# A change to a kernel

A Trainium2 kernel in raw Bass. Each change is traced through the code before it is run; then its result is given, and at the end why.

## The inputs

From the reference program:

~~~python
D_MODEL = 1024
BATCH = 1
SEQ = 128
DEPTH = 1
DEC_BATCH = 1
DEC_SEQ = 512
PAST_LEN = 128
GRID_W = 64
Q_BLOCK = 128
RMS_EPS = 1e-6
ROPE_THETA = 10000.0
N_MOD = 6
H_A = 8
KV_A = 2
HD_A = 128
H_B = 8
Q_LORA = 256
KV_LORA = 128
NOPE_B = 128
ROPE_B = 64
VD_B = 128
N_EXPERTS = 64
TOP_K = 8
N_GROUPS = 8
TOPK_GROUPS = 4
D_EXPERT = 256
D_SHARED = 256
ROUTED_SCALE = 2.5
EXPERT_BLOCK = 128
IN_SIZES = (H_A * HD_A, KV_A * HD_A, KV_A * HD_A, Q_LORA, KV_LORA, ROPE_B, D_MODEL, D_MODEL)
D_IN = H_A * HD_A + 2 * KV_A * HD_A + Q_LORA + KV_LORA + ROPE_B + 2 * D_MODEL
kernel_name = 'hybrid_gqa_mla_moe_diffusion_step'
~~~

The reference program's inputs, by name, type and shape:

~~~text
x_prompt: float32 [1, 128, 1024]
x_sample: float32 [1, 512, 1024]
c: float32 [1, 1024]
cache_gqa_k: float32 [1, 1, 2, 128, 128]
cache_gqa_v: float32 [1, 1, 2, 128, 128]
cache_mla_ckv: float32 [1, 1, 128, 128]
cache_mla_krope: float32 [1, 1, 128, 64]
c_ctx: float32 [1024]
w_mod: float32 [1, 1024, 6144]
b_mod: float32 [1, 6144]
norm1_g: float32 [1, 1024]
norm2_g: float32 [1, 1024]
w_in: float32 [1, 1024, 4032]
gqa_qn: float32 [1, 128]
gqa_kn: float32 [1, 128]
mla_qa_g: float32 [1, 256]
mla_kva_g: float32 [1, 128]
w_qb: float32 [1, 256, 1536]
w_kvb: float32 [1, 128, 2048]
mla_qn_nope: float32 [1, 128]
mla_qn_rope: float32 [1, 64]
mla_kn_nope: float32 [1, 128]
mla_kn_rope: float32 [1, 64]
w_oa: float32 [1, 1024, 1024]
w_ob: float32 [1, 1024, 1024]
w_out: float32 [1, 1024, 1024]
w_router: float32 [1, 1024, 64]
router_bias: float32 [1, 64]
w_e1: float32 [1, 64, 1024, 256]
w_e3: float32 [1, 64, 1024, 256]
w_e2: float32 [1, 64, 256, 1024]
w_s1: float32 [1, 1024, 256]
w_s3: float32 [1, 1024, 256]
w_s2: float32 [1, 256, 1024]
~~~

## The kernel

This version passes the check below. Parts that the changes do not touch are left out, as marked.

~~~python
from contextlib import ExitStack
import numpy as np
import concourse.bass as bass
from concourse import mybir
F32 = mybir.dt.float32
F32R = mybir.dt.float32r
I32 = mybir.dt.int32
ALU = mybir.AluOpType
ACT = mybir.ActivationFunctionType
AX_X = mybir.AxisListType.X
P = 128
D = 1024
SEQ, LAT, PAST = 128, 512, 128
TOK = SEQ + LAT
NT = TOK // P
KT = D // P
GRID_W = 64
EPS = 1e-6
THETA = 10000.0
N_MOD = 6
HA, KVA, HD = 8, 2, 128
HB, QL, KVL, NOPE, ROPE, VD = 8, 256, 128, 128, 64, 128
KEYS = TOK + PAST
NK = KEYS // P
NE, TOPK, NG, TOPG = 64, 8, 8, 4
FE = 256
ROUTED_SCALE = 2.5
BIG = 1e30
OVF = TOK * TOPK // P
NBLK = NE + OVF
RING = 4
C_QA, C_KA, C_VA = 0, 1024, 1280
C_CQ, C_CKV, C_KR = 1536, 1792, 1920
C_GA, C_GB = 1984, 3008
ZN = C_GA - C_KA
Z_K, Z_V, Z_CQ, Z_CKV, Z_KR = 0, 256, 512, 768, 896
# ... lines 37 to 41 left out
    def at(self, off, *shape, rows=P):
        n = int(np.prod(shape))
        t, base = (self.tensors[0], 0) if off < self.border else (self.tensors[1], self.border)
        v = t[0:rows, off - base:off - base + n]
        if len(shape) == 2:
            v = v.rearrange("p (a b) -> p a b", a=shape[0])
        if len(shape) == 3:
            v = v.rearrange("p (a b c) -> p a b c", a=shape[0], b=shape[1])
        return v
# ... lines 51 to 54 left out
def build(nc, I, O, S, ctx):
    def sb(name, shape, dt=F32):
        return ctx.enter_context(nc.sbuf_tensor(name, shape, dt))
    def sem(name):
        return ctx.enter_context(nc.semaphore(name))
    M_H, M_OA, M_OB, M_R, M_SC, M_TB = 0, 5120, 10240, 15360, 31744, 40320
    M_END = M_TB + 9728
    mem_at = -(-nc.sbuf_base // 32) * 32
    mem = Mem(sb("mem_h", [P, M_OA]), sb("mem", [P, M_END - M_OA]), M_OA)
# ... lines 64 to 71 left out
    psum = ctx.enter_context(nc.psum_tensor("psum", [P, 4096], F32))
    def bank(b, n=1):
        return psum[:, b * 512:(b + n) * 512]
# ... lines 75 to 91 left out
    SCALE_A = float(HD) ** -0.5
    SCALE_B = float(NOPE + ROPE) ** -0.5
# ... lines 94 to 126 left out
        def __init__(self, eng, s, n=0):
# ... lines 128 to 169 left out
        def _(pool):
            pool.memset(nhalf[:, :], -0.5).then_inc(s_p, 1)
            pool.memset(invlen[:, 0:2], 1.0 / HD).then_inc(s_p, 1)
            pool.memset(invlen[:, 2:3], 1.0 / QL).then_inc(s_p, 1)
            pool.memset(invlen[:, 3:4], 1.0 / KVL).then_inc(s_p, 1)
            pool.memset(invlen[:, 4:5], 1.0 / ROPE).then_inc(s_p, 1)
            pool.wait_ge(s_sqx, NT)
            pool.wait_ge(s_p, 5)
            pool.tensor_scalar(ss, ss, 1.0 / D, EPS, ALU.mult, ALU.add).then_inc(s_p, 1)
            pool.wait_ge(s_p, 6)
            pool.tensor_tensor(rstd, ss, nhalf[:, 0:NT], ALU.pow).then_inc(s_rstd, 1)
# ... lines 181 to 264 left out
    wkvb_at = -(-nc.sbuf_base // 32) * 32
# ... lines 266 to 299 left out
        def _(sp):
            for g in range(KVA):
                sp.dma_start(cache[:, g * HD:(g + 1) * HD], I["cache_gqa_k"][0, 0, g]).then_inc(s_cache, 16)
                sp.dma_start(vA[:, 1, g, :], I["cache_gqa_v"][0, 0, g]).then_inc(s_vc, 16)
            sp.dma_start(cache[:, 256:384], I["cache_mla_ckv"][0, 0]).then_inc(s_cache, 16)
            sp.dma_start(cache[:, 384:448], I["cache_mla_krope"][0, 0]).then_inc(s_cache, 16)
            sp.dma_start(kgB, I["mla_kva_g"].to_broadcast([P, KVL])).then_inc(s_cache, 16)
            sp.dma_start(wq, w_in_v[:, :, C_QA:C_KA]).then_inc(s_wq, 16)
            sp.dma_start(wkvb, I["w_kvb"][0]).then_inc(s_wkvb, 16)
            sp.wait_ge(s_zn, 1)
            for g in range(KVA):
                sp.dma_start(O["gk"][0, 0, g], zn[0][:, Z_K + g * HD:Z_K + (g + 1) * HD]).then_inc(s_out, 16)
                sp.dma_start(O["gv"][0, 0, g], vA[:, 0, g, :]).then_inc(s_out, 16)
            sp.dma_start(O["ckv"][0, 0], zn[0][:, Z_CKV:Z_CKV + KVL]).then_inc(s_out, 16)
            sp.dma_start(O["kr"][0, 0], zn[0][:, Z_KR:Z_KR + ROPE]).then_inc(s_out, 16)
            sp.wait_ge(s_out, 16 * 6)
# ... lines 316 to 379 left out
        def _(pool):
            for t in range(NT):
                pool.wait_ge(s_zm, t + 1)
                pool.tensor_scalar(ss, ss, EPS, None, ALU.add).then_inc(s_p2, 1)
                pool.wait_ge(s_p2, t + 1)
                pool.tensor_tensor(rstd, ss, nhalf[:, 0:5], ALU.pow).then_inc(s_zr, 1)
# ... lines 386 to 465 left out
    MODS = 4
# ... lines 467 to 470 left out
    PROJECT = ((0, 1), (2, 3), (4,), (), ())
    s_mrow = sem("s_mrow")
    KEY_TILES = [2, 3, 4, 5, 1]
# ... lines 474 to 478 left out
    def attend(kind, oT, kT_of, v_of):
# ... lines 480 to 482 left out
        s = {n: nc.alloc_semaphore(name=f"s_{kind}_{n}") for n in names}
        nh = HA
        NS = 2 if mla else 1
# ... lines 486 to 488 left out
                def _(sp):
                    for q, w, c in ((0, w_in_v, C_GA), (1, w_oa_v, 0)):
                        sp.dma_start(wraw[0][:, q], w[:, :, c:c + P]).then_inc(s_mwf, 16)
            else:
                @block.sync
                def _(sp):
                    sp.dma_start(modrow, I["b_mod"][:, 2 * D:6 * D].to_broadcast([2, MODS * D])).then_inc(s["br"], 16)
                    sp.dma_start(gainrow, I["norm2_g"].to_broadcast([2, D])).then_inc(s["br"], 16)
                    sp.dma_start(wmh, w_mod_v[:, :, 2 * D:2 * D + 512]).then_inc(s["wm"], 16)
                    with sp.Fori(1, nh) as h:
                        sp.wait_ge(s["M"], h)
                        sp.dma_start(wmh, w_mod_v[:, :, bass.ds(h * 512 + 2 * D, 512)]).then_inc(s["wm"], 16)
                    sp.wait_ge(s["mr"], 1)
                    sp.dma_start(S["mod_rows"].rearrange("(v y) d -> y v d", y=2),
                                 modrow.rearrange("y (v d) -> y v d", v=MODS)).then_inc(s_mrow, 16)
                    sp.wait_ge(s_mrow, 16)
# ... lines 505 to 545 left out
                def values(h, t):
                    pe.wait_ge(s["TeV"], NT * h + t + 1)
                    if t == 0:
                        pe.wait_ge(s["vh"], h + 1)
                        if not mla:
                            pe.wait_ge(s["Me"], h + 1)
                        pe.matmul(pC, vh[:, 0, :], pTc, start=True, stop=True).then_inc(s["C"], 1)
                        return
                    pe.wait_ge(s["TeA"], (NT - 1) * h + t)
                    if t == 1:
                        pe.wait_ge(s["Oe"], h + 1)
                    for j, kt in enumerate(KEY_TILES):
                        mm = pe.matmul(pO[:, (t - 1) * P:t * P], vh[:, kt, :], pT[:, j, (t - 1) * P:t * P],
                                       start=(j == 0), stop=(j == 4))
                    if t == NT - 1:
                        mm.then_inc(s["O"], 1)
# ... lines 562 to 646 left out
            def _(pool):
                ns = NT * NS
                def prep(h):
                    pool.wait_ge(s["ms"], h + 1)
                    pool.tensor_tensor(hrs[:, 0:ns], hss[:, 0:ns], nhalf[:, 0:ns], ALU.pow).then_inc(s["rs"], 1)
                def copy_v(h):
                    pool.tensor_copy(vh, v_of(h)).then_inc(s["vh"], 1)
                prep(0)
                copy_v(0)
                with pool.Fori(0, nh - 1) as h:
                    prep(h + 1)
                    pool.wait_ge(s["O"], h + 1)
                    copy_v(h + 1)
# ... lines 660 to 771 left out
    kss = [small[:, 100 + 6 * b:106 + 6 * b] for b in range(2)]
    krs = [small[:, 112 + 6 * b:118 + 6 * b] for b in range(2)]
    names = ("kv", "sq", "ss", "ms", "rs", "kn", "v", "T", "e")
    sk = {n: sem(f"s_k_{n}") for n in names}
    KV = NOPE + VD
    pKV = [psum[:, 1536 * b:1536 * (b + 1)].rearrange("p (k c) -> p k c", c=KV) for b in range(2)]
    pKT = psum[:, 3072:3072 + KEYS]
    with nc.Block() as block:
        @block.sync
        def _(sp):
            sp.dma_start(wqb, I["w_qb"][0].rearrange("(k p) n -> p k n", p=P)).then_inc(s_wqb, 16)
        @block.tensor
        def _(pe):
            pe.wait_ge(s_wkvb, 16)
            def expand(h, b, first=False):
                if not first:
                    pe.wait_ge(sk["v"], h)
                for kt in range(NK):
                    mm = pe.matmul(pKV[b][:, kt, :], ckvT[:, kt * P:(kt + 1) * P], wkvb[:, bass.ds(h * KV, KV)],
# ... lines 791 to 811 left out
        def _(act):
            def squares(h, b):
                act.wait_ge(sk["kv"], h + 1)
                act.activation(kz[b].rearrange("p (k d) -> p k d", k=NK), pKV[b][:, :, 0:NOPE], ACT.Square)\
                   .then_inc(sk["sq"], 1)
            def take_v(h, b):
                act.wait_ge(sk["kn"], h + 1)
                act.activation(vB[:, :, bass.ds(h, 1), :].rearrange("p k a d -> p k (a d)"), pKV[b][:, :, NOPE:KV],
                               ACT.Copy).then_inc(sk["v"], 1)
            act.sem_inc(sk["v"], 1)
            squares(0, 0)
            with act.Fori(0, HB // 2 - 1) as i:
                for b in range(2):
                    squares(2 * i + b + 1, 1 - b)
                    take_v(2 * i + b, b)
            squares(HB - 1, 1)
            take_v(HB - 2, 0)
            take_v(HB - 1, 1)
        @block.gpsimd
        def _(pool):
            with pool.Fori(0, HB // 2) as i:
                for b in range(2):
                    pool.wait_ge(sk["ms"], 2 * i + b + 1)
                    pool.tensor_tensor(krs[b], kss[b], nhalf[:, 0:NK], ALU.pow).then_inc(sk["rs"], 1)
# ... lines 836 to 866 left out
    HALF = TOK // 2
    def parts(name, byte):
        return nc.alloc_sbuf_tensor_at(name, [P, KT, TOK], F32R, offset=byte)
    def wparts(name, byte):
        return nc.alloc_sbuf_tensor_at(name, [P, 2, KT, P], F32R, offset=byte)
    hHi, hLo = parts("h_hi", mem_at + 4 * M_R), parts("h_lo", mem_at + 4 * M_H)
# ... lines 873 to 880 left out
    s_mw = [sem(f"s_mw{b}") for b in range(2)]
    s_wout = sem("s_wout")
    names = ("wh", "wl", "xh", "xl", "g", "mm", "sig", "x", "m")
    sg = {n: sem(f"s_g_{n}") for n in names}
    with nc.Block() as block:
        def over_chunks(eng, do):
            for phase in range(2):
                do(phase, 8 * phase, 0, 0)
                do(phase, 8 * phase + 1, 1, 1)
                with eng.Fori(1, KT // 2) as i:
                    for b in range(2):
                        do(phase, 2 * i + 8 * phase + b, 2 * i + b, b)
        @block.sync
        def _(sp):
            def load(phase, c, j, b):
                if isinstance(c, int) and c == 0:
                    return
                if not (isinstance(c, int) and c == 1):
                    sp.wait_ge(sg["mm"], c - 1)
                for q, (w, o) in enumerate((((w_in_v, C_GA), (w_oa_v, 0)), ((w_in_v, C_GB), (w_ob_v, 0)))[phase]):
                    sp.dma_start(wraw[b][:, q], w[:, :, bass.ds(j * P + o, P)]).then_inc(s_mw[b], 16)
                if isinstance(c, int) and c == 1:
                    sp.dma_start(wout, I["w_out"][0].rearrange("(k p) n -> p k n", p=P)).then_inc(s_wout, 16)
            over_chunks(sp, load)
        @block.tensor
        def _(pe):
            def chunk(phase, c, j, b):
                if not (isinstance(c, int) and c < 2):
                    pe.wait_ge(sg["m"], 2 * c - 2)
                for q, (hi, lo) in enumerate((((hHi, hLo), (oAHi, oALo)), ((hHi, hLo), (oBHi, oBLo)))[phase]):
                    pe.wait_ge(sg["wl"], 2 * c + q + 1)
                    for f in range(2):
                        cols_ = slice(f * HALF, (f + 1) * HALF)
                        out = bank(4 * b + 2 * q + f)[:, 0:HALF]
                        for k in range(KT):
                            if isinstance(c, int) and j == 0 and f == 0 and (phase == 0 or q == 1):
                                pe.wait_ge(sg["xl"], 8 * (q + phase) + k + 1)
                            pe.matmul(out, whi[b][:, q, k, :], hi[:, k, cols_], start=(k == 0), stop=False)
                            pe.matmul(out, whi[b][:, q, k, :], lo[:, k, cols_], start=False, stop=False)
                            mm = pe.matmul(out, wlo[b][:, q, k, :], hi[:, k, cols_], start=False,
                                           stop=(k == KT - 1))
                    mm.then_inc(sg["g" if q == 0 else "mm"], 1)
            over_chunks(pe, chunk)
# ... lines 924 to 962 left out
        def _(pool):
            def weights_lo(phase, c, j, b):
                for q in range(2):
                    pool.wait_ge(sg["wh"], 2 * c + q + 1)
                    pool.tensor_tensor(wlo[b][:, q, :, :], wraw[b][:, q], whi[b][:, q, :, :].bitcast(F32),
                                       ALU.subtract).then_inc(sg["wl"], 1)
            over_chunks(pool, weights_lo)
        @block.vector
        def _(dve):
            def rows_lo(n, hi, lo, raw):
                for k in range(KT):
                    dve.wait_ge(sg["xh"], 8 * n + k + 1)
                    dve.tensor_tensor(lo[:, k, :], raw[:, k, :], hi[:, k, :].bitcast(F32), ALU.subtract).then_inc(sg["xl"], 1)
            def combine(phase, c, j, b):
                if isinstance(c, int) and c == 0:
                    rows_lo(0, hHi, hLo, hT)
                    rows_lo(1, oAHi, oALo, oA)
                if isinstance(c, int) and c == 8:
                    rows_lo(2, oBHi, oBLo, oB)
                dve.wait_ge(sg["sig"], c + 1)
                dve.wait_ge(sg["mm"], c + 1)
                for f in range(2):
                    m = mT[:, bass.ds(j, 1), f * HALF:(f + 1) * HALF].rearrange("p a t -> p (a t)")
                    y = bank(4 * b + 2 + f)[:, 0:HALF]
                    if phase == 0:
                        dve.tensor_tensor(m, sig[f], y, ALU.mult).then_inc(sg["m"], 1)
                    else:
                        dve.tensor_tensor(part[f], sig[f], y, ALU.mult).then_inc(sg["x"], 1)
                if phase == 1:
                    dve.wait_ge(sg["x"], 2 * c - 14)
                    for f in range(2):
                        m = mT[:, bass.ds(j, 1), f * HALF:(f + 1) * HALF].rearrange("p a t -> p (a t)")
                        dve.tensor_tensor(m, m, part[f], ALU.add).then_inc(sg["m"], 1)
            over_chunks(dve, combine)
    modb = mem.at(M_OA, 8, D)
    h2T = hT
    x1 = mem.at(M_TB, NT, D)
    xres = [mem.at(M_TB + 5120 + 1024 * b, D) for b in range(2)]
    h2 = mem.at(M_TB + 7168, D)
# ... lines 1002 to 1018 left out
    tabs = mem.at(M_TB + 9288, NBLK + RING, 4).bitcast(I32)
    w13 = [mem.at(M_R + 6144 * ((u + 1) % RING), 2, KT, FE) for u in range(RING)]
    w2 = [mem.at(M_R + 6144 * ((u + 1) % RING) + 4096, 2, D) for u in range(RING)]
    SH = RING - 1
# ... lines 1023 to 1141 left out
        def _(act):
            for t in range(NT):
                act.wait_ge(sr["x"], 2 * t + 2)
                if t >= 1:
                    act.wait_ge(sr["hp"], t)
                    act.wait_ge(s_hp, 16 * t)
                act.activation(h2p, x1[:, t, :], ACT.Square, accum_out=RS1).then_inc(sr["sq"], 1)
                act.wait_ge(sr["h"], 2 * t + 2)
                act.activation(h2p.rearrange("q (k p) -> q k p", k=KT), h2.rearrange("q (p k) -> q k p", k=KT),
                               ACT.Copy).then_inc(sr["hp"], 1)
                act.wait_ge(sr["T"], t + 1)
                act.activation(h2T[:, 4:8, t * P:(t + 1) * P], bank(5).rearrange("p (k t) -> p k t", k=4), ACT.Copy)\
                   .then_inc(sr["teA"], 1)
                act.wait_ge(sr["lg"], t + 1)
                act.activation(sc[:, t, :], bank(6)[:, t * NE:(t + 1) * NE], ACT.Sigmoid).then_inc(sr["sc"], 1)
        @block.gpsimd
        def _(pool):
            for t in range(NT):
                pool.wait_ge(sr["sq"], t + 1)
                pool.tensor_scalar(RS1, RS1, 1.0 / D, EPS, ALU.mult, ALU.add).then_inc(sr["ms"], 1)
                pool.wait_ge(sr["ms"], t + 1)
                pool.tensor_tensor(RS2, RS1, nhalf[:, 0:1], ALU.pow).then_inc(sr["rs"], 1)
# ... lines 1164 to 1192 left out
    B0 = M_TB + 5120
    hs = mem.at(B0, FE)
    gg = mem.at(B0 + 256, FE)
    gT = mem.at(B0 + 512, 2, P)
# ... lines 1197 to 1212 left out
    s_acc = sem("s_acc")
# ... lines 1214 to 1223 left out
    s_w13 = [sem(f"s_w13_{u}") for u in range(RING)]
    s_w2 = [sem(f"s_w2_{u}") for u in range(RING)]
    w13_src = [I[n][0].rearrange("e (p k) n -> p e k n", k=KT) for n in ("w_e1", "w_e3")]
    w2_src = I["w_e2"][0].rearrange("e (f p) n -> p e f n", p=P)
    def load_w13(sp, n, u):
        for a in range(2):
            sp.dma_start(w13[u][:, a], w13_src[a][:, bass.ds(n, 1)].rearrange("p e k n -> p (e k) n"))\
              .then_inc(s_w13[u], 16)
    def load_w2(sp, n, u):
        sp.dma_start(w2[u], w2_src[:, bass.ds(n, 1)].rearrange("p e f n -> p (e f) n")).then_inc(s_w2[u], 16)
    xg = [mem.at(B0 + 768 + 1024 * b, D) for b in range(2)]
    xT = mem.at(B0 + 2816, KT, P)
    yb = [mem.at(M_OB + 2560 + 1024 * b, D) for b in range(2)]
    held = sb("held", [1, 2])
    gi = [sb(f"gi{b}", [P, 1], I32) for b in range(2)]
    si = sb("si", [P, 1], I32)
    names = ("gi", "si", "Tx", "xeV", "xeA", "u", "sl", "g", "Th", "te", "y", "yV", "yA", "z")
    se = {n: sem(f"s_e_{n}") for n in names}
    s_xg = [sem(f"s_xg{b}") for b in range(2)]
    s_sc = sem("s_sc")
    pX, pH, pG, pY = psum[:, 0:1024], bank(2), bank(3), psum[:, 2048:3072]
    def wslot(tab, n, w):
        return tab[:, bass.ds(n, 1), w:w + 1].rearrange("p n w -> p (n w)")
    with nc.Block() as block:
        @block.sync
        def _(sp):
            for u in range(SH):
                load_w13(sp, u, u)
                load_w2(sp, u, u)
            for t in range(NT - 1):
                sp.wait_ge(sh["ye"], t + 1)
                sp.dma_start(S["sums"][t * P:(t + 1) * P, :], ysh[:, t, :]).then_inc(s_acc, 16)
            sp.wait_ge(s_tsc, 16 * NT * TOPK)
            sp.dma_start(tabs[:, 0:NBLK, :], S["slots"].rearrange("(p n) w -> p n w", n=NBLK)).then_inc(s_tab, 16)
            sp.wait_ge(sh["ye"], NT)
            sp.dma_start(S["sums"][(NT - 1) * P:NT * P, :], ysh[:, NT - 1, :]).then_inc(s_acc, 16)
        @block.tensor
        def _(pe):
# ... lines 1262 to 1305 left out
        def _(act):
            def silu(t):
                act.wait_ge(sh["h"], t + 1)
                act.activation(hs, up_bank(t)[:, 0:FE], ACT.Silu).then_inc(sh["si"], 1)
            silu(0)
            for t in range(NT):
                act.wait_ge(sh["T"], t + 1)
                act.activation(gT.rearrange("p f t -> p (f t)"), bank(1)[:, 0:256], ACT.Copy).then_inc(sh["te"], 1)
                if t + 1 < NT:
                    act.wait_ge(sh["g"], t + 1)
                    silu(t + 1)
                act.wait_ge(sh["y"], t + 1)
                act.activation(ysh[:, t, :], bank(2, 2), ACT.Copy).then_inc(sh["ye"], 1)
        @block.gpsimd
        def _(pool):
            pool.wait_ge(s_tin, 16)
            for n in range(NT * TOPK):
                if n % TOPK == 0:
                    pool.wait_ge(s_k8, 2 * (n // TOPK + 1))
                pool.indirect_dma_start(out=S["slots"], out_offset=bass.IndirectOffsetOnAxis(ap=kidx[:, n:n + 1], axis=0),
                                        in_=recs[:, n, :], in_offset=None,
                                        bounds_check=P * NBLK - 1, oob_is_err=False).then_inc(s_tsc, 16)
            pool.wait_ge(s_tab, 16)
            pool.wait_ge(s_hp, 16 * NT)
            pool.wait_ge(se["z"], 2)
            for n in range(2):
                pool.tensor_copy(gi[n][:, :], wslot(tabs, n, 0)).then_inc(se["gi"], 1)
                pool.wait_ge(se["gi"], n + 1)
                pool.indirect_dma_start(out=xg[n], out_offset=None, in_=S["h2"],
                                        in_offset=bass.IndirectOffsetOnAxis(ap=gi[n][:, 0:1], axis=0),
                                        bounds_check=TOK - 1, oob_is_err=False).then_inc(s_xg[n], 16)
        @block.vector
        def _(dve):
            def product(t):
                dve.wait_ge(sh["si"], t + 1)
                if t >= 1:
                    dve.wait_ge(sh["T"], t)
                dve.tensor_tensor(gg, hs, up_bank(t)[:, FE:2 * FE], ALU.mult).then_inc(sh["g"], 1)
            chain = Chain(dve, s_rv)
            dve.wait_ge(s_hp, 16 * NT)
            select(dve, NT - 1)
            product(0)
            dve.wait_ge(s_cnt, 1)
# ... lines 1349 to 1388 left out
                    dve.tensor_scalar(ecol, ecol, float(NE - 1), None, ALU.min).then_inc(s_ec, 1)
                    chain(dve.tensor_scalar(nblk[:, :], oend[0:1, NE - 1:NE], float(NE), None, ALU.add))
            dve.wait_ge(s_k8, 2 * NT)
            for b in range(2):
                dve.memset(xg[b], 0.0).then_inc(se["z"], 1)
            dve.wait_ge(s_er, 1)
            chain(dve.tensor_copy(ove[:, :], bank(7)[0:1, 0:P]))
            for t in range(2, NT):
                product(t)
    with nc.Block() as block:
        def run(eng, step, total=None):
            for u in range(RING):
                step(u, 0, u, lambda k, u=u: None if u >= k else False)
            with eng.Fori(1, NE // RING) as i:
                for u in range(RING):
                    step(RING * i + u, i, u, lambda k: None)
            nb = eng.value_load(nblk[0:1, 0:1], min_val=NE, max_val=NBLK)
            with eng.Fori(NE // RING, NBLK // RING + 1) as i:
                with eng.If(RING * i - 3 < nb):
                    for u in range(RING):
                        n = RING * i + u
                        step(n, i, u, lambda k, n=n: n - k < nb)
            return nb
        def due(eng, cond, what):
            if cond is None:
                what()
            elif cond is not False:
                with eng.If(cond):
                    what()
        @block.sync
        def _(sp):
            def step(n, u):
                if not (isinstance(n, int) and n < SH):
                    if not (isinstance(n, int) and n < RING):
                        sp.wait_ge(se["u"], n - RING + 1)
                    load_w13(sp, n, u)
                if not (isinstance(n, int) and n <= SH):
                    if not (isinstance(n, int) and n <= RING):
                        sp.wait_ge(se["y"], n - RING)
                    load_w2(sp, n - 1, (u - 1) % RING)
# ... lines 1429 to 1450 left out
        @block.gpsimd
        def _(pool):
            pool.wait_ge(s_acc, 16 * NT)
            def hold(pool, c=0):
                pool.tensor_tensor(held[:, c:c + 1], nhalf[0:1, 0:1], nhalf[0:1, 0:1], ALU.add)
            def step(n, i, u, guard):
                first = isinstance(n, int)
                def gather():
                    if first and u < 2:
                        return
                    pool.wait_ge(se["Tx"], n - 1)
                    pool.tensor_copy(gi[u % 2][:, :], wslot(tabs, n, 0)).then_inc(se["gi"], 1)
                    pool.wait_ge(se["gi"], n + 1)
                    hold(pool)
                    pool.indirect_dma_start(out=xg[u % 2], out_offset=None, in_=S["h2"],
                                            in_offset=bass.IndirectOffsetOnAxis(ap=gi[u % 2][:, 0:1], axis=0),
                                            bounds_check=TOK - 1, oob_is_err=False).then_inc(s_xg[u % 2], 16)
                def scatter():
                    m = n - 3
                    if not (first and u == 3):
                        pool.wait_ge(s_sc, 16 * m)
                        hold(pool, 1)
                    pool.tensor_copy(si[:, :], wslot(tabs, m, 0)).then_inc(se["si"], 1)
                    pool.wait_ge(se["si"], m + 1)
                    pool.wait_ge(se["yV"], m + 1)
                    pool.wait_ge(se["yA"], m + 1)
                    hold(pool)
                    pool.indirect_dma_start(out=S["sums"], out_offset=bass.IndirectOffsetOnAxis(ap=si[:, 0:1], axis=0),
                                            in_=yb[(u - 3) % 2], in_offset=None, compute_op=ALU.add,
                                            bounds_check=TOK - 1, oob_is_err=False).then_inc(s_sc, 16)
                due(pool, guard(0), gather)
                due(pool, guard(3), scatter)
            nb = run(pool, step)
            pool.wait_ge(s_sc, nb * 16)
        @block.tensor
        def _(pe):
            def step(n, i, u, guard):
                def turn_x():
                    pe.wait_ge(s_xg[u % 2], 32 * i + 16 * (u // 2 + 1))
                    for k in range(KT):
                        tr = pe.transpose(pX[:, k * P:(k + 1) * P], xg[u % 2][:, k * P:(k + 1) * P], ident[:, :])
                    tr.then_inc(se["Tx"], 1)
                def down():
                    v = (u - 2) % RING
                    pe.wait_ge(se["te"], n - 1)
                    pe.wait_ge(s_w2[v], 16 * (i + 1 if u >= 2 else i))
                    if not (isinstance(n, int) and u == 2):
                        pe.wait_ge(se["yV"], n - 2)
                        pe.wait_ge(se["yA"], n - 2)
                    for c in range(2):
                        for f in range(2):
                            mm = pe.matmul(pY[:, c * 512:(c + 1) * 512], gT[:, f, :],
                                           w2[v][:, f, c * 512:(c + 1) * 512], start=(f == 0), stop=(f == 1))
                    mm.then_inc(se["y"], 1)
                def turn_g():
                    pe.wait_ge(se["g"], n)
                    for f in range(2):
                        tr = pe.transpose(pG[:, f * P:(f + 1) * P], gg[:, f * P:(f + 1) * P], ident[:, :])
                    tr.then_inc(se["Th"], 1)
                def up():
                    pe.wait_ge(se["xeV"], n + 1)
                    pe.wait_ge(se["xeA"], n + 1)
                    pe.wait_ge(s_w13[u], 32 * (i + 1))
                    for k in range(KT):
                        mm = pe.matmul(pH.rearrange("p (a n) -> p a n", a=2), xT[:, k, :], w13[u][:, :, k, :],
                                       start=(k == 0), stop=(k == KT - 1))
                    mm.then_inc(se["u"], 1)
                due(pe, guard(0), turn_x)
                due(pe, guard(2), down)
                due(pe, guard(1), turn_g)
                due(pe, guard(0), up)
            run(pe, step)
        @block.scalar
        def _(act):
            def step(n, i, u, guard):
                def take_x():
                    act.wait_ge(se["Tx"], n + 1)
                    act.activation(xT[:, 4:8, :].rearrange("p k t -> p (k t)"), pX[:, 512:1024], ACT.Copy)\
                       .then_inc(se["xeA"], 1)
                def take_y():
                    m = n - 2
                    act.wait_ge(se["y"], m + 1)
                    if not (isinstance(n, int) and m < 2):
                        act.wait_ge(s_sc, 16 * (m - 1))
                    act.activation(yb[u % 2][:, 512:1024], pY[:, 512:1024], ACT.Copy,
                                   scale=wslot(tabs, m, 2).bitcast(F32)).then_inc(se["yA"], 1)
                def silu():
                    act.wait_ge(se["u"], n + 1)
                    if not (isinstance(n, int) and u == 0):
                        act.wait_ge(se["g"], n)
                    act.activation(hs, pH[:, 0:FE], ACT.Silu).then_inc(se["sl"], 1)
                due(act, guard(0), take_x)
                due(act, guard(2), take_y)
                due(act, guard(0), silu)
            run(act, step)
        @block.vector
        def _(dve):
            def step(n, i, u, guard):
                def take_x():
                    dve.wait_ge(se["Tx"], n + 1)
                    dve.tensor_copy(xT[:, 0:4, :].rearrange("p k t -> p (k t)"), pX[:, 0:512]).then_inc(se["xeV"], 1)
                def take_y():
                    m = n - 2
                    dve.wait_ge(se["y"], m + 1)
                    if not (isinstance(n, int) and m < 2):
                        dve.wait_ge(s_sc, 16 * (m - 1))
                    dve.tensor_scalar(yb[u % 2][:, 0:512], pY[:, 0:512], wslot(tabs, m, 2).bitcast(F32), None,
                                      ALU.mult).then_inc(se["yV"], 1)
                def take_g():
                    dve.wait_ge(se["Th"], n)
                    dve.tensor_copy(gT.rearrange("p f t -> p (f t)"), pG[:, 0:256]).then_inc(se["te"], 1)
                def product():
                    dve.wait_ge(se["sl"], n + 1)
                    dve.tensor_tensor(gg, hs, pH[:, FE:2 * FE], ALU.mult).then_inc(se["g"], 1)
                due(dve, guard(0), take_x)
                due(dve, guard(2), take_y)
                due(dve, guard(1), take_g)
                due(dve, guard(0), product)
            run(dve, step)
    yt = mem.at(M_R, NT, D)
    s_yt = [sem(f"s_yt{t}") for t in range(NT)]
    s_cb = sem("s_cb")
    s_cc = sem("s_cc")
    s_fin = sem("s_fin")
    with nc.Block() as block:
        @block.sync
        def _(sp):
            for t in range(NT):
                sp.dma_start(yt[:, t, :], S["sums"][t * P:(t + 1) * P, :]).then_inc(s_yt[t], 16)
        @block.scalar
        def _(act):
            for t in range(NT):
                act.wait_ge(s_cc, t + 1)
                dst = O["yp"][0] if t == 0 else O["ys"][0, (t - 1) * P:t * P, :]
                act.dma_start(dst, yt[:, t, :]).then_inc(s_fin, 16)
            act.wait_ge(s_fin, 16 * NT)
        @block.vector
        def _(dve):
            for t in range(NT):
                r = yt[:, t, :]
                dve.wait_ge(s_yt[t], 16)
                dve.tensor_tensor(r, r, g2b[:, min(t, 1), :], ALU.mult).then_inc(s_cb, 1)
                dve.wait_ge(s_cb, t + 1)
                dve.tensor_tensor(r, r, x1[:, t, :], ALU.add).then_inc(s_cc, 1)
def rope_tables(width):
    t = np.arange(LAT)
    axis = width // 2
# ... lines 1598 to 1627 left out
_INS = ["x_prompt", "x_sample", "c", "cache_gqa_k", "cache_gqa_v", "cache_mla_ckv", "cache_mla_krope", "c_ctx",
# ... lines 1629 to 1631 left out
_OUTS = [("yp", (1, SEQ, D)), ("ys", (1, LAT, D)), ("gk", (1, 1, KVA, SEQ, HD)), ("gv", (1, 1, KVA, SEQ, HD)),
         ("ckv", (1, 1, SEQ, KVL)), ("kr", (1, 1, SEQ, ROPE))]
def kernel(**inputs):
# ... lines 1635 to 1638 left out
    for name, a in [(n, inputs[n]) for n in _INS] + list(constants().items()):
        a = np.ascontiguousarray(a)
        arrays[f"in_{name}"] = a
        ins[name] = nc.dram_tensor(f"in_{name}", a.shape, mybir.dt.from_np(a.dtype), kind="ExternalInput").ap()
    outs = {n: nc.dram_tensor(f"out_{n}", s, F32, kind="ExternalOutput").ap() for n, s in _OUTS}
    scratch = {
        "mod_rows": nc.dram_tensor("mod_rows", [8, D], F32, kind="Internal").ap(),
        "h2": nc.dram_tensor("h2", [TOK, D], F32, kind="Internal").ap(),
        "slots": nc.dram_tensor("slots", [P * NBLK, 4], I32, kind="Internal").ap(),
        "sums": nc.dram_tensor("sums", [TOK, D], F32, kind="Internal").ap(),
    }
    program(nc, ins, outs, scratch)
    r = run_bass_kernel_spmd(nc, [arrays], core_ids=[0])
    return tuple(r.results[0][f"out_{n}"] for n, _ in _OUTS)
~~~

## The check

Each version is built for the chip and then run in the instruction-level simulator with its race detector on. The run must end, and the outputs must be finite and agree with the reference within bounds. A version can fail by a data race, a semaphore race, a deadlock, NaN or inf, wrong values, a read of memory that it has not written, or a refusal by the build. The simulator fills memory that was never written with NaN and refuses most reads of bytes that still belong to an earlier tile.

## Change 1, to the kernel above

~~~diff
--- before.py
+++ after.py
@@ -772,7 +772,7 @@
     kss = [small[:, 100 + 6 * b:106 + 6 * b] for b in range(2)]
     krs = [small[:, 112 + 6 * b:118 + 6 * b] for b in range(2)]
     names = ("kv", "sq", "ss", "ms", "rs", "kn", "v", "T", "e")
-    sk = {n: sem(f"s_k_{n}") for n in names}
+    sk = {n: nc.alloc_semaphore(name=f"s_k_{n}") for n in names}
     KV = NOPE + VD
     pKV = [psum[:, 1536 * b:1536 * (b + 1)].rearrange("p (k c) -> p k c", c=KV) for b in range(2)]
     pKT = psum[:, 3072:3072 + KEYS]
@@ -881,7 +881,7 @@
     s_mw = [sem(f"s_mw{b}") for b in range(2)]
     s_wout = sem("s_wout")
     names = ("wh", "wl", "xh", "xl", "g", "mm", "sig", "x", "m")
-    sg = {n: sem(f"s_g_{n}") for n in names}
+    sg = {n: nc.alloc_semaphore(name=f"s_g_{n}") for n in names}
     with nc.Block() as block:
         def over_chunks(eng, do):
             for phase in range(2):
@@ -994,6 +994,8 @@
                         m = mT[:, bass.ds(j, 1), f * HALF:(f + 1) * HALF].rearrange("p a t -> p (a t)")
                         dve.tensor_tensor(m, m, part[f], ALU.add).then_inc(sg["m"], 1)
             over_chunks(dve, combine)
+    nc.clear_and_free_semaphores(list(sk.values()) + list(sg.values()))
+    nc.all_engine_barrier()
     modb = mem.at(M_OA, 8, D)
     h2T = hT
     x1 = mem.at(M_TB, NT, D)
@@ -1224,7 +1226,7 @@
     s_w13 = [sem(f"s_w13_{u}") for u in range(RING)]
     s_w2 = [sem(f"s_w2_{u}") for u in range(RING)]
     w13_src = [I[n][0].rearrange("e (p k) n -> p e k n", k=KT) for n in ("w_e1", "w_e3")]
-    w2_src = I["w_e2"][0].rearrange("e (f p) n -> p e f n", p=P)
+    w2_src = I["w_e2"][0].rearrange("e (p f) n -> p e f n", p=P)
     def load_w13(sp, n, u):
         for a in range(2):
             sp.dma_start(w13[u][:, a], w13_src[a][:, bass.ds(n, 1)].rearrange("p e k n -> p (e k) n"))\
@@ -1232,16 +1234,28 @@
     def load_w2(sp, n, u):
         sp.dma_start(w2[u], w2_src[:, bass.ds(n, 1)].rearrange("p e f n -> p (e f) n")).then_inc(s_w2[u], 16)
     xg = [mem.at(B0 + 768 + 1024 * b, D) for b in range(2)]
-    xT = mem.at(B0 + 2816, KT, P)
-    yb = [mem.at(M_OB + 2560 + 1024 * b, D) for b in range(2)]
+    yb = [mem.at(M_H + 4096, D), mem.at(B0 + 2816, D)]
+    def halves(name, byte, *shape):
+        return nc.alloc_sbuf_tensor_at(name, [P, *shape], F32R, offset=byte)
+    wHi13 = [halves(f"e_whi13_{b}", mem_at + 4 * o, 2, KT, FE) for b, o in enumerate((M_H, M_OA + 2048))]
+    wHi2 = [halves(f"e_whi2_{b}", mem_at + 4 * o, 2, D) for b, o in enumerate((M_OB + 1024, M_OB + 3072))]
+    ring_at = [mem_at + 4 * (M_R + 6144 * ((u + 1) % RING)) for u in range(RING)]
+    wLo13 = [halves(f"e_wlo13_{u}", ring_at[u], 2, KT, FE) for u in range(RING)]
+    wLo2 = [halves(f"e_wlo2_{u}", ring_at[u] + 4 * 4096, 2, D) for u in range(RING)]
+    xHi, xLo = halves("e_xhi", wkvb_at, KT, P), halves("e_xlo", wkvb_at + 4 * 1024, KT, P)
+    gHi, gLo = halves("e_ghi", mem_at + 4 * (B0 + 512), 2, P), halves("e_glo", mem_at + 4 * (B0 + 3840), 2, P)
     held = sb("held", [1, 2])
     gi = [sb(f"gi{b}", [P, 1], I32) for b in range(2)]
     si = sb("si", [P, 1], I32)
-    names = ("gi", "si", "Tx", "xeV", "xeA", "u", "sl", "g", "Th", "te", "y", "yV", "yA", "z")
+    names = ("gi", "si", "Tx", "xh", "xl", "h13", "l13", "h2", "l2V", "l2P", "u", "sl", "g", "Th", "gh", "gl", "y", "ye",
+             "z")
     se = {n: sem(f"s_e_{n}") for n in names}
     s_xg = [sem(f"s_xg{b}") for b in range(2)]
-    s_sc = sem("s_sc")
+    s_zero = sem("s_zero")
+    s_acc0 = sem("s_acc0")
+    s_sc = [sem(f"s_sc{b}") for b in range(2)]
     pX, pH, pG, pY = psum[:, 0:1024], bank(2), bank(3), psum[:, 2048:3072]
+    sums = [S["sums"], S["sums1"]]
     def wslot(tab, n, w):
         return tab[:, bass.ds(n, 1), w:w + 1].rearrange("p n w -> p (n w)")
     with nc.Block() as block:
@@ -1250,6 +1264,9 @@
             for u in range(SH):
                 load_w13(sp, u, u)
                 load_w2(sp, u, u)
+            sp.wait_ge(s_zero, 1)
+            for t in range(NT):
+                sp.dma_start(S["sums1"][t * P:(t + 1) * P, :], xg[1]).then_inc(s_acc0, 16)
             for t in range(NT - 1):
                 sp.wait_ge(sh["ye"], t + 1)
                 sp.dma_start(S["sums"][t * P:(t + 1) * P, :], ysh[:, t, :]).then_inc(s_acc, 16)
@@ -1327,7 +1344,8 @@
                                         bounds_check=P * NBLK - 1, oob_is_err=False).then_inc(s_tsc, 16)
             pool.wait_ge(s_tab, 16)
             pool.wait_ge(s_hp, 16 * NT)
-            pool.wait_ge(se["z"], 2)
+            pool.wait_ge(se["z"], 1)
+            pool.wait_ge(s_acc0, 16 * NT)
             for n in range(2):
                 pool.tensor_copy(gi[n][:, :], wslot(tabs, n, 0)).then_inc(se["gi"], 1)
                 pool.wait_ge(se["gi"], n + 1)
@@ -1342,6 +1360,7 @@
                     dve.wait_ge(sh["T"], t)
                 dve.tensor_tensor(gg, hs, up_bank(t)[:, FE:2 * FE], ALU.mult).then_inc(sh["g"], 1)
             chain = Chain(dve, s_rv)
+            dve.memset(xg[1], 0.0).then_inc(s_zero, 1)
             dve.wait_ge(s_hp, 16 * NT)
             select(dve, NT - 1)
             product(0)
@@ -1389,21 +1408,21 @@
                     dve.tensor_scalar(ecol, ecol, float(NE - 1), None, ALU.min).then_inc(s_ec, 1)
                     chain(dve.tensor_scalar(nblk[:, :], oend[0:1, NE - 1:NE], float(NE), None, ALU.add))
             dve.wait_ge(s_k8, 2 * NT)
-            for b in range(2):
-                dve.memset(xg[b], 0.0).then_inc(se["z"], 1)
+            dve.memset(xg[0], 0.0).then_inc(se["z"], 1)
             dve.wait_ge(s_er, 1)
             chain(dve.tensor_copy(ove[:, :], bank(7)[0:1, 0:P]))
             for t in range(2, NT):
                 product(t)
     with nc.Block() as block:
-        def run(eng, step, total=None):
-            for u in range(RING):
-                step(u, 0, u, lambda k, u=u: None if u >= k else False)
-            with eng.Fori(1, NE // RING) as i:
+        LAST = NE // RING - 1
+        def run(eng, step):
+            for n in range(2 * RING):
+                step(n, n // RING, n % RING, lambda k, n=n: None if n >= k else False)
+            with eng.Fori(2, LAST) as i:
                 for u in range(RING):
                     step(RING * i + u, i, u, lambda k: None)
             nb = eng.value_load(nblk[0:1, 0:1], min_val=NE, max_val=NBLK)
-            with eng.Fori(NE // RING, NBLK // RING + 1) as i:
+            with eng.Fori(LAST, NBLK // RING + 1) as i:
                 with eng.If(RING * i - 3 < nb):
                     for u in range(RING):
                         n = RING * i + u
@@ -1451,12 +1470,13 @@
         @block.gpsimd
         def _(pool):
             pool.wait_ge(s_acc, 16 * NT)
+            pool.wait_ge(s_acc0, 16 * NT)
             def hold(pool, c=0):
                 pool.tensor_tensor(held[:, c:c + 1], nhalf[0:1, 0:1], nhalf[0:1, 0:1], ALU.add)
             def step(n, i, u, guard):
                 first = isinstance(n, int)
                 def gather():
-                    if first and u < 2:
+                    if first and n < 2:
                         return
                     pool.wait_ge(se["Tx"], n - 1)
                     pool.tensor_copy(gi[u % 2][:, :], wslot(tabs, n, 0)).then_inc(se["gi"], 1)
@@ -1465,25 +1485,35 @@
                     pool.indirect_dma_start(out=xg[u % 2], out_offset=None, in_=S["h2"],
                                             in_offset=bass.IndirectOffsetOnAxis(ap=gi[u % 2][:, 0:1], axis=0),
                                             bounds_check=TOK - 1, oob_is_err=False).then_inc(s_xg[u % 2], 16)
+                def lo_w2():
+                    v = (u - 2) % RING
+                    pool.wait_ge(se["h2"], n - 1)
+                    pool.tensor_tensor(wLo2[v][:, 1, :], w2[v][:, 1, :], wHi2[v % 2][:, 1, :].bitcast(F32),
+                                       ALU.subtract).then_inc(se["l2P"], 1)
                 def scatter():
-                    m = n - 3
-                    if not (first and u == 3):
-                        pool.wait_ge(s_sc, 16 * m)
+                    m, b = n - 3, (u - 3) % 2
+                    if not (first and m < 2):
+                        pool.wait_ge(s_sc[b], 32 * i + 16 * ((u - 3) // 2))
                         hold(pool, 1)
                     pool.tensor_copy(si[:, :], wslot(tabs, m, 0)).then_inc(se["si"], 1)
                     pool.wait_ge(se["si"], m + 1)
-                    pool.wait_ge(se["yV"], m + 1)
-                    pool.wait_ge(se["yA"], m + 1)
+                    pool.wait_ge(se["ye"], m + 1)
                     hold(pool)
-                    pool.indirect_dma_start(out=S["sums"], out_offset=bass.IndirectOffsetOnAxis(ap=si[:, 0:1], axis=0),
-                                            in_=yb[(u - 3) % 2], in_offset=None, compute_op=ALU.add,
-                                            bounds_check=TOK - 1, oob_is_err=False).then_inc(s_sc, 16)
+                    pool.indirect_dma_start(out=sums[b], out_offset=bass.IndirectOffsetOnAxis(ap=si[:, 0:1], axis=0),
+                                            in_=yb[b], in_offset=None, compute_op=ALU.add,
+                                            bounds_check=TOK - 1, oob_is_err=False).then_inc(s_sc[b], 16)
                 due(pool, guard(0), gather)
+                due(pool, guard(2), lo_w2)
                 due(pool, guard(3), scatter)
             nb = run(pool, step)
-            pool.wait_ge(s_sc, nb * 16)
+            pool.wait_ge(s_sc[0], (nb + 1) // 2 * 16)
+            pool.wait_ge(s_sc[1], nb // 2 * 16)
         @block.tensor
         def _(pe):
+            def thrice(out, xh, xl, wh, wl, first, last):
+                pe.matmul(out, xh, wh, start=first, stop=False)
+                pe.matmul(out, xl, wh, start=False, stop=False)
+                return pe.matmul(out, xh, wl, start=False, stop=last)
             def step(n, i, u, guard):
                 def turn_x():
                     pe.wait_ge(s_xg[u % 2], 32 * i + 16 * (u // 2 + 1))
@@ -1492,15 +1522,16 @@
                     tr.then_inc(se["Tx"], 1)
                 def down():
                     v = (u - 2) % RING
-                    pe.wait_ge(se["te"], n - 1)
-                    pe.wait_ge(s_w2[v], 16 * (i + 1 if u >= 2 else i))
-                    if not (isinstance(n, int) and u == 2):
-                        pe.wait_ge(se["yV"], n - 2)
-                        pe.wait_ge(se["yA"], n - 2)
+                    pe.wait_ge(se["gl"], n - 1)
+                    pe.wait_ge(se["l2V"], n - 1)
+                    pe.wait_ge(se["l2P"], n - 1)
+                    if not (isinstance(n, int) and n == 2):
+                        pe.wait_ge(se["ye"], n - 2)
                     for c in range(2):
+                        cs = slice(c * 512, (c + 1) * 512)
                         for f in range(2):
-                            mm = pe.matmul(pY[:, c * 512:(c + 1) * 512], gT[:, f, :],
-                                           w2[v][:, f, c * 512:(c + 1) * 512], start=(f == 0), stop=(f == 1))
+                            mm = thrice(pY[:, cs], gHi[:, f, :], gLo[:, f, :], wHi2[v % 2][:, f, cs], wLo2[v][:, f, cs],
+                                        f == 0, f == 1)
                     mm.then_inc(se["y"], 1)
                 def turn_g():
                     pe.wait_ge(se["g"], n)
@@ -1508,12 +1539,11 @@
                         tr = pe.transpose(pG[:, f * P:(f + 1) * P], gg[:, f * P:(f + 1) * P], ident[:, :])
                     tr.then_inc(se["Th"], 1)
                 def up():
-                    pe.wait_ge(se["xeV"], n + 1)
-                    pe.wait_ge(se["xeA"], n + 1)
-                    pe.wait_ge(s_w13[u], 32 * (i + 1))
+                    pe.wait_ge(se["xl"], 2 * n + 2)
+                    pe.wait_ge(se["l13"], 2 * n + 2)
                     for k in range(KT):
-                        mm = pe.matmul(pH.rearrange("p (a n) -> p a n", a=2), xT[:, k, :], w13[u][:, :, k, :],
-                                       start=(k == 0), stop=(k == KT - 1))
+                        mm = thrice(pH.rearrange("p (a n) -> p a n", a=2), xHi[:, k, :], xLo[:, k, :],
+                                    wHi13[u % 2][:, :, k, :], wLo13[u][:, :, k, :], k == 0, k == KT - 1)
                     mm.then_inc(se["u"], 1)
                 due(pe, guard(0), turn_x)
                 due(pe, guard(2), down)
@@ -1522,52 +1552,88 @@
             run(pe, step)
         @block.scalar
         def _(act):
+            def hi_w13(n, i, u):
+                act.wait_ge(s_w13[u], 32 * (i + 1))
+                for a in range(2):
+                    act.activation(wHi13[u % 2][:, a], w13[u][:, a], ACT.Copy).then_inc(se["h13"], 1)
             def step(n, i, u, guard):
                 def take_x():
                     act.wait_ge(se["Tx"], n + 1)
-                    act.activation(xT[:, 4:8, :].rearrange("p k t -> p (k t)"), pX[:, 512:1024], ACT.Copy)\
-                       .then_inc(se["xeA"], 1)
+                    for h in range(2):
+                        act.activation(xHi[:, 4 * h:4 * h + 4, :].rearrange("p k t -> p (k t)"),
+                                       pX[:, 512 * h:512 * (h + 1)], ACT.Copy).then_inc(se["xh"], 1)
+                def next_w13():
+                    if not (isinstance(n, int) and n == 0):
+                        act.wait_ge(se["u"], n)
+                    hi_w13(n + 1, i + (u + 1) // RING, (u + 1) % RING)
                 def take_y():
                     m = n - 2
                     act.wait_ge(se["y"], m + 1)
                     if not (isinstance(n, int) and m < 2):
-                        act.wait_ge(s_sc, 16 * (m - 1))
-                    act.activation(yb[u % 2][:, 512:1024], pY[:, 512:1024], ACT.Copy,
-                                   scale=wslot(tabs, m, 2).bitcast(F32)).then_inc(se["yA"], 1)
+                        act.wait_ge(s_sc[u % 2], 32 * i + 16 * ((u - 2) // 2))
+                    act.activation(yb[u % 2], pY, ACT.Copy, scale=wslot(tabs, m, 2).bitcast(F32)).then_inc(se["ye"], 1)
+                def take_g():
+                    act.wait_ge(se["Th"], n)
+                    if not (isinstance(n, int) and n < 2):
+                        act.wait_ge(se["y"], n - 1)
+                    act.activation(gHi[:, :, :].rearrange("p f t -> p (f t)"), pG[:, 0:256], ACT.Copy)                       .then_inc(se["gh"], 1)
+                def hi_w2():
+                    act.wait_ge(s_w2[u], 16 * (i + 1))
+                    if not (isinstance(n, int) and n < 2):
+                        act.wait_ge(se["y"], n - 1)
+                    act.activation(wHi2[u % 2][:, :, :], w2[u], ACT.Copy).then_inc(se["h2"], 1)
                 def silu():
                     act.wait_ge(se["u"], n + 1)
-                    if not (isinstance(n, int) and u == 0):
+                    if not (isinstance(n, int) and n == 0):
                         act.wait_ge(se["g"], n)
                     act.activation(hs, pH[:, 0:FE], ACT.Silu).then_inc(se["sl"], 1)
                 due(act, guard(0), take_x)
+                due(act, guard(-1), next_w13)
                 due(act, guard(2), take_y)
+                due(act, guard(1), take_g)
+                due(act, guard(0), hi_w2)
                 due(act, guard(0), silu)
+            act.wait_ge(s_acc, 16 * NT)
+            hi_w13(0, 0, 0)
             run(act, step)
         @block.vector
         def _(dve):
+            def lo_w13(n, u):
+                for a in range(2):
+                    dve.wait_ge(se["h13"], 2 * n + a + 1)
+                    dve.tensor_tensor(wLo13[u][:, a], w13[u][:, a], wHi13[u % 2][:, a].bitcast(F32), ALU.subtract)                       .then_inc(se["l13"], 1)
             def step(n, i, u, guard):
                 def take_x():
-                    dve.wait_ge(se["Tx"], n + 1)
-                    dve.tensor_copy(xT[:, 0:4, :].rearrange("p k t -> p (k t)"), pX[:, 0:512]).then_inc(se["xeV"], 1)
-                def take_y():
-                    m = n - 2
-                    dve.wait_ge(se["y"], m + 1)
-                    if not (isinstance(n, int) and m < 2):
-                        dve.wait_ge(s_sc, 16 * (m - 1))
-                    dve.tensor_scalar(yb[u % 2][:, 0:512], pY[:, 0:512], wslot(tabs, m, 2).bitcast(F32), None,
-                                      ALU.mult).then_inc(se["yV"], 1)
+                    for h in range(2):
+                        dve.wait_ge(se["xh"], 2 * n + h + 1)
+                        dve.tensor_tensor(xLo[:, 4 * h:4 * h + 4, :].rearrange("p k t -> p (k t)"),
+                                          pX[:, 512 * h:512 * (h + 1)],
+                                          xHi[:, 4 * h:4 * h + 4, :].bitcast(F32).rearrange("p k t -> p (k t)"),
+                                          ALU.subtract).then_inc(se["xl"], 1)
+                def next_w13():
+                    lo_w13(n + 1, (u + 1) % RING)
                 def take_g():
-                    dve.wait_ge(se["Th"], n)
-                    dve.tensor_copy(gT.rearrange("p f t -> p (f t)"), pG[:, 0:256]).then_inc(se["te"], 1)
+                    dve.wait_ge(se["gh"], n)
+                    dve.tensor_tensor(gLo[:, :, :].rearrange("p f t -> p (f t)"), pG[:, 0:256],
+                                      gHi[:, :, :].bitcast(F32).rearrange("p f t -> p (f t)"), ALU.subtract)                       .then_inc(se["gl"], 1)
+                def lo_w2():
+                    dve.wait_ge(se["h2"], n + 1)
+                    dve.tensor_tensor(wLo2[u][:, 0, :], w2[u][:, 0, :], wHi2[u % 2][:, 0, :].bitcast(F32),
+                                      ALU.subtract).then_inc(se["l2V"], 1)
                 def product():
                     dve.wait_ge(se["sl"], n + 1)
-                    dve.tensor_tensor(gg, hs, pH[:, FE:2 * FE], ALU.mult).then_inc(se["g"], 1)
+                    dve.tensor_tensor(gg.rearrange("p (f q) -> p q f", f=2), hs.rearrange("p (q f) -> p q f", f=2),
+                                      pH[:, FE:2 * FE].rearrange("p (q f) -> p q f", f=2), ALU.mult)\
+                       .then_inc(se["g"], 1)
                 due(dve, guard(0), take_x)
-                due(dve, guard(2), take_y)
+                due(dve, guard(-1), next_w13)
                 due(dve, guard(1), take_g)
+                due(dve, guard(0), lo_w2)
                 due(dve, guard(0), product)
+            lo_w13(0, 0)
             run(dve, step)
     yt = mem.at(M_R, NT, D)
+    yt1 = mem.at(M_R + 5120, NT, D)
     s_yt = [sem(f"s_yt{t}") for t in range(NT)]
     s_cb = sem("s_cb")
     s_cc = sem("s_cc")
@@ -1576,7 +1642,8 @@
         @block.sync
         def _(sp):
             for t in range(NT):
-                sp.dma_start(yt[:, t, :], S["sums"][t * P:(t + 1) * P, :]).then_inc(s_yt[t], 16)
+                sp.dma_start(yt[:, t, :], sums[0][t * P:(t + 1) * P, :]).then_inc(s_yt[t], 16)
+                sp.dma_start(yt1[:, t, :], sums[1][t * P:(t + 1) * P, :]).then_inc(s_yt[t], 16)
         @block.scalar
         def _(act):
             for t in range(NT):
@@ -1588,9 +1655,11 @@
         def _(dve):
             for t in range(NT):
                 r = yt[:, t, :]
-                dve.wait_ge(s_yt[t], 16)
+                dve.wait_ge(s_yt[t], 32)
+                dve.tensor_tensor(r, r, yt1[:, t, :], ALU.add).then_inc(s_cb, 1)
+                dve.wait_ge(s_cb, 2 * t + 1)
                 dve.tensor_tensor(r, r, g2b[:, min(t, 1), :], ALU.mult).then_inc(s_cb, 1)
-                dve.wait_ge(s_cb, t + 1)
+                dve.wait_ge(s_cb, 2 * t + 2)
                 dve.tensor_tensor(r, r, x1[:, t, :], ALU.add).then_inc(s_cc, 1)
 def rope_tables(width):
     t = np.arange(LAT)
@@ -1646,6 +1715,7 @@
         "h2": nc.dram_tensor("h2", [TOK, D], F32, kind="Internal").ap(),
         "slots": nc.dram_tensor("slots", [P * NBLK, 4], I32, kind="Internal").ap(),
         "sums": nc.dram_tensor("sums", [TOK, D], F32, kind="Internal").ap(),
+        "sums1": nc.dram_tensor("sums1", [TOK, D], F32, kind="Internal").ap(),
     }
     program(nc, ins, outs, scratch)
     r = run_bass_kernel_spmd(nc, [arrays], core_ids=[0])
~~~

### Trace

1. The diff, in order.
 - `sk`, `sg`: taken by `nc.alloc_semaphore`, then cleared and freed after the gate block, followed by a barrier.
 - `w2_src`: row split changes from `(f p)` to `(p f)`.
 - Buffers: `xT` goes; `yb` moves; F32R halves `wHi13`, `wHi2`, `wLo13`, `wLo2`, `xHi`, `xLo`, `gHi`, `gLo` arrive. `s_sc` becomes two semaphores and `sums` two DRAM tensors. `si` stays single.
 - Shared block: `xg[1]` is zeroed early and copied to `sums1` (`s_zero`, `s_acc0`).
 - `run`: 8 steps unrolled, `Fori(2, 15)`, then a guarded loop from 15.
 - Pool: `lo_w2` added, scatter alternates. PE: three matmuls per product. ACT makes high halves, DVE low halves.
 - Tail: `yt1` is added to `yt`.

2. Semaphore clearing. No printed DMA increments `sk` or `sg`, and neither is used after the gate block. The clear follows the `nc.Block()` exit and precedes `nc.all_engine_barrier()`. No printed line leaves a waiter across it.

3. Row order. `w2` now puts row 2p+f at partition p, slice f. `product` writes `gg` through `p (f q) -> p q f` from `hs` through `p (q f) -> p q f`, so gg[128f+q] = hs[2q+f]·pH[256+2q+f]. After `turn_g`, partition q of slice f is hidden index 2q+f. The contraction matches.

4. Space, in fp32 columns. B0 = 40320+5120 = 45440.
 - `xg` ends at 48256, `yb[1]` is 48256..49280, `gLo` 49280..49536, and `tabs` starts at 49608.
 - `wHi13[0]` is 0..4096, `yb[0]` 4096..5120, `wHi13[1]` 7168..11264, `wHi2` 11264..13312 and 13312..15360, up to M_R.
 - `xHi`/`xLo` take 2048 columns at `wkvb_at`, the size of an [P, 8·256] `wkvb`; what else lies there is left out, as are the places of `ysh`, `g2b` and `h2p`. `act.wait_ge(s_acc, 16 * NT)` precedes the first `wHi13` write, so outstanding reads of `ysh` by the sums DMAs are finished.

5. Early zero. `xg[1]` spans M_TB+6912..7936 and overlaps the old `h2` at 7168..8192. Is `h2` still read? Its printed reader is ACT's copy into `h2p` in the previous block. The hp DMA appears to read `h2p`, since ACT waits for `s_hp` before rewriting that; `h2p`'s address is left out. SP waits for `s_zero`, copies five times, and Pool waits for `s_acc0` at 80 before gather 1 overwrites `xg[1]`. `se["z"]` now reaches 1, and 1 is awaited.

6. Loop trips. Unrolled n = 0..7, then i = 2..14 gives 8..59, then i = 15..26 gives 60..107 under guards. At nb = 104 the last scatter is n = 106, i = 26, and 104-3 < 104 holds. `guard(-1)` makes block n+1's halves only if n+1 < nb; n = 59 prepares block 60, always valid.

7. Expert weights. ACT at step n waits `se["u"] >= n`, then writes `wHi13[(n+1)%2]`, last used by `up(n-1)`: safe. The DVE subtraction in place waits for `h13`, one half at a time. `up(n)` waits `l13 >= 2n+2`. SP reloads the slot after `u >= n-3`, which is up(n-4). `hi_w2(n)` waits `y >= n-1`, down(n-2), the previous user of that parity. Pool's `lo_w2` at n handles block n-2 and count n-1; DVE's `l2V` at n-1 is the same block.

8. Is there a cycle? At step n, PE needs `l2P >= n-1` from Pool step n, whose gather needs only `Tx >= n-1`. For n = 3 to 62, `hi_w2(n)` needs SP's w2 load at SP step n+1, which needs `u >= n-2` and `y >= n-3`; both are earlier. At n = 2, `down(0)` needs `gl`, `l2V`, `l2P` ≥ 1, all produced from steps 1 and 0 and Pool step 2. No cycle appears in printed lines.

9. PSUM. `pX` is reread only after `xl`, awaited by `up(n)` before `turn_x(n+1)`; ACT and DVE both read its two banks, and DVE reads each only after waiting for ACT's `xh` of that bank. `pG` is rewritten after `down` waited for `gl`. `pH` is rewritten after `turn_g` waited `g`. `pY` is rewritten after `ye`. Each DVE subtraction has one PSUM input, as the Trainium skill's PSUM page requires, and Pool touches SBUF only.

10. `take_y` counts. At n = 4 (i=1, u=0, m=2) the wait is `s_sc[0] >= 32-16 = 16`: scatter 0. At n = 9 (i=2, u=1, m=7): 64-16 = 48, scatters 1, 3, 5. Correct for `yb`.

11. Scatter waits. n = 5 (m=2, b=0): 32 + 16·((1-3)//2) = 16, scatter 0. Each sums tensor therefore has one accumulate in flight, as the skill's DMA page asks for accumulating DMAs on the same bytes.

12. But what did the old `pool.wait_ge(s_sc, 16 * m)` also close? It stood before `pool.tensor_copy(si[:, :], wslot(tabs, m, 0))`, so every earlier scatter had finished reading its offsets in `si`. Now trace `si`.
 - n = 3: si gets slot 0, scatter 0 issues with `ap=si[:, 0:1]`.
 - n = 4: m = 1 < 2, no wait on either `s_sc`; si is rewritten. The waits between are `Tx >= 3`, `gi >= 5` and `h2 >= 3`, none produced by scatter 0's completion.
 - n = 5: the wait covers scatter 0 only, while scatter 1 may still use si. Every later trip repeats this: m waits for m-2, never m-1.

13. Does Pool order close it? The GPSIMD page of the Trainium skill says consecutive Pool instructions are no barrier between the Q7 cores, and that a pair of cores generates the descriptors. The copy runs on all eight, so a core outside that pair may rewrite its partitions before the pair has read them. The `se["gi"]` wait follows a tensor copy and says nothing of scatter m-1's DMA. `gi` differs: it has two buffers, and `Tx >= n-1` implies through `s_xg` that gather n-2 completed. `held` has separate columns for the two `hold` uses, which suggests unsynchronised Pool accesses do matter. How the race detector dates the offset read is not printed.

14. Tail. Final waits are (nb+1)//2·16 and nb//2·16, the correct parity counts. `s_yt` reaches 32, and `s_cb` 2t+1 and 2t+2 match. `yt1` at M_R+5120 reuses the dead ring.

15. Weighing. Counts, banks and arithmetic close. The one open access is the rewrite of the single `si` with the previous scatter unfinished, met first at n = 4 and on every trip. A data race is forecast; the residual doubt is whether the offsets count as consumed at issue.

Verdict before the run: it fails with a data race (chance of passing: 40 in 100).

### Result

The version failed with a data race.

~~~text
RaceCondition: Single-core race (core 0)
WRITE(si) without proper synchronization with prior op READ(si) that updates s_sc0 to 16, but this WRITE only waited on s_sc0 >= 0.
Prior Instruction I-5162 :  PL DMACopy out=[dt.float32@sums_set:[[1024, 640], [1, 1024]]] in=[dt.float32@mem_h_set+4096:[[5120, 128], [1, 1024]], dt.int32@si_set:[[1, 128], [1, 1]], R[Pool_val_639_5160]] queue=qPoolDynamic mode=Copy oob_is_err=False cce_op=AluOpType.add single_packet=False ant_dge_precooked=False  update:S[s_sc0]+=16
Current Instruction I-5172 :  PL TensorCopy out=[dt.int32@si_set:[[1, 128], [1, 1]]] in=[dt.int32@mem_set+44492:[[44928, 128], [1, 1]]]  update:S[s_e_si]++1
~~~

## Trying a fix

Step 12 found it: at n = 4 the TensorCopy (`mem_set+44492`, slot 1 of `tabs`) rewrites `si` with `s_sc0 >= 0` waited, while scatter 0, which brings `s_sc0` to 16, still reads it. Each parity needs its own offset column; `gi` already has two buffers.

~~~diff
--- before.py
+++ after.py
@@ -1247,5 +1247,5 @@
     held = sb("held", [1, 2])
     gi = [sb(f"gi{b}", [P, 1], I32) for b in range(2)]
-    si = sb("si", [P, 1], I32)
+    si = sb("si", [P, 2], I32)
     names = ("gi", "si", "Tx", "xh", "xl", "h13", "l13", "h2", "l2V", "l2P", "u", "sl", "g", "Th", "gh", "gl", "y", "ye",
              "z")
@@ -1496,9 +1496,9 @@
                         pool.wait_ge(s_sc[b], 32 * i + 16 * ((u - 3) // 2))
                         hold(pool, 1)
-                    pool.tensor_copy(si[:, :], wslot(tabs, m, 0)).then_inc(se["si"], 1)
+                    pool.tensor_copy(si[:, b:b + 1], wslot(tabs, m, 0)).then_inc(se["si"], 1)
                     pool.wait_ge(se["si"], m + 1)
                     pool.wait_ge(se["ye"], m + 1)
                     hold(pool)
-                    pool.indirect_dma_start(out=sums[b], out_offset=bass.IndirectOffsetOnAxis(ap=si[:, 0:1], axis=0),
+                    pool.indirect_dma_start(out=sums[b], out_offset=bass.IndirectOffsetOnAxis(ap=si[:, b:b + 1], axis=0),
                                             in_=yb[b], in_offset=None, compute_op=ALU.add,
                                             bounds_check=TOK - 1, oob_is_err=False).then_inc(s_sc[b], 16)
~~~

Scatters 0 and 1 now use different columns. From m = 2 the existing wait on `s_sc[b]` covers scatter m-2, the last reader of that column: 16 at n = 5 and 6, 32 at n = 7 and 8. The counts stay, and four more bytes per partition should fit. The access pattern resembles `kidx[:, n:n + 1]`. The main risk is a later fault hidden behind this one, in the guarded trips, an unprinted address or the tail; a pass is likelier. Chance of passing: 80 in 100.

The patched version passed the check.

The patched version passes, so a column of `si` per parity closes the reported pair and no second fault showed; it was not run on a chip. The patch cures the fault: the wait for scatter m-2 now guards the column being rewritten. It adds no wait and gives up no part of the change. "Each parity needs its own offset column" is too strong: waiting for scatter m-1 would also order the rewrite.

## Why change 1 failed

The deciding rule comes from the message: the checker holds the offset read open until Pool is ordered after the scatter's completion, here by a wait on its semaphore.

Before the change, `pool.wait_ge(s_sc, 16 * m)` counted every scatter before m, so one `si` was enough. Splitting `s_sc` by parity removed that.

At n = 4 the completed `gi` copy also stands between the two on the Pool queue, so harm on a chip is unclear (not run).

The trace in hindsight. The forecast was right, and step 12 decided it.

Step 9 is false in "Each DVE subtraction has one PSUM input": `lo_w13` and `lo_w2` read SBUF only; the limit of one still holds. Its "`pX` is reread only after `xl`" is also false as written: the DVE subtraction that raises `xl` itself reads `pX` after ACT has. What waits for `xl` is the rewrite by `turn_x(n+1)`, so the order still closes.

Step 13 is false in "separate columns for the two `hold` uses": there are three calls, and column 0 serves both the gather and the last scatter call. What it "suggests" was a guess.

Step 13 also leaves out that the `gi` wait needs all eight cores past a copy queued after the previous scatter, on trips that gather. The last trips, n = nb to nb+2, scatter without a gather, so they have no such wait before `si` is rewritten.

Steps 4 and 5 left `wkvb_at` neighbours and `h2p` open; the patched version passes with those lines as change 1 left them.

To carry over. When one completion semaphore is split into two by parity, list every buffer the old wait protected: a single-buffered operand, here the scatter's offset tile, needs a copy per parity or a wait on the immediately preceding transfer, unless something else orders its rewrite.
